# A change to a kernel

A Trainium2 kernel in Tile. Each change is traced through the code before it is run; then its result is given, and at the end why.

## The inputs

From the reference program:

~~~python
D_MODEL = 1024
BATCH = 1
SEQ = 512
DEPTH = 2
GRID_W = 64
CTX_LEN = 256
N_MIXERS = 2
N_LAYERS_A = (DEPTH + N_MIXERS - 1) // N_MIXERS
N_LAYERS_B = DEPTH // N_MIXERS
N_MOD = 6
NORM_EPS = 1e-6
CHUNK = 128
GMLP_WIDTH = 2 * D_MODEL
GMLP_GROUP_CH = 128
GMLP_GROUPS = GMLP_WIDTH // GMLP_GROUP_CH
LN_EPS = 1e-5
RWKV_HEAD = 64
RWKV_HEADS = D_MODEL // RWKV_HEAD
DECAY_LORA = 64
AAA_LORA = 64
GATE_LORA = 160
GN_EPS = 64e-5
N_DIR = 2
N_GROUPS = 4
EXPERTS_PER_GROUP = 8
N_EXPERTS = N_GROUPS * EXPERTS_PER_GROUP
EXPERT_HIDDEN = 512
TOP_K = 2
MOE_BLOCK = 128
HEAD_DIM = 64
BLOCK = 128
A_HEADS = 8
A_KV_HEADS = 2
A_WINDOW = 128
B_HEADS = 8
B_CONFIGS = ((128, 1), (512, 4), (2048, 16))
NUM_BUCKETS = 32
MAX_DISTANCE = 2048
C_HEADS = 16
C_Q_RANK = 256
C_KV_RANK = 128
C_NOPE = 64
C_ROPE = 32
C_V = 64
ROPE_THETA = 10000.0
EPS = 1e-6
A_WIDTH = A_HEADS * HEAD_DIM
A_KV_WIDTH = A_KV_HEADS * HEAD_DIM
B_WIDTH = B_HEADS * HEAD_DIM
AB_WIDTH = A_WIDTH + B_WIDTH
def setup_inputs(seed=0):
    out = dict(first_inputs(seed))
    for name, value in second_inputs(seed + 1).items():
        if name != "x":
            out[name + "_2"] = value
    return out
def setup_inputs(seed=0):
    import zlib
    import numpy as np
    out = dict(_drawn_inputs(seed))
    spreads = {}
    factors = {'ga_b_in': 4.689,
     'ga_ln_g': 3.171,
     'ga_ln_b': 8.0,
     'ga_b_out': 4.057,
     'rw_w1': 6.46,
     'rw_w2': 7.443,
     'rw_a1': 2.755,
     'rw_k_k': 2.849,
     'rw_ln_g': 2.81,
     'rw_ln_b': 8.0,
     'moe_b_grp': 4.407,
     'moe_b_exp': 7.235,
     'norm_w_2': 8.0,
     'ab_sinks_2': 8.0,
     'c_q_norm_2': 8.0,
     'c_kv_norm_2': 8.0,
     'final_norm_2': 2.817}
    for name, (base, spread) in spreads.items():
        noise = np.random.default_rng([zlib.crc32(name.encode()), seed]).standard_normal(out[name].shape)
        drawn = base * np.exp(spread * noise) if base else spread * noise
        out[name] = jnp.asarray(drawn.astype(out[name].dtype))
    for name, factor in factors.items():
        out[name] = (out[name] * factor).astype(out[name].dtype)
    return out
~~~

## The kernel

This version passes the check below. Parts that the changes do not touch are left out, as marked.

~~~python
import math
from contextlib import ExitStack
import numpy as np
import concourse.bass as bass
import concourse.tile as tile
from concourse import mybir
from concourse.masks import make_identity
F32 = mybir.dt.float32
F32R = mybir.dt.float32r
BF = mybir.dt.bfloat16
I32 = mybir.dt.int32
U32 = mybir.dt.uint32
AF = mybir.ActivationFunctionType
OP = mybir.AluOpType
PSUM = bass.MemoryType.PSUM
DRAM = bass.MemoryType.DRAM
P = 128
# ... lines 18 to 21 left out
NE = 32
EPG = 8
RING = (7, 11)
FIXED = 2
HEAVY = (12, 10)
U = 64
# ... lines 28 to 53 left out
def split(nc, x, hi, lo):
    nc.scalar.copy(hi, x)
# ... lines 56 to 86 left out
class W2:
    def __init__(self, K, src, n=4096):
        self.t = []
        nb, raw = K.wn
        for o in range(0, n, 2048):
            m = min(2048, n - o)
            hi, lo = [K.wa.tile([P, 2048], F32R, name=t, tag=t, bufs=nb) for t in ("wh", "wl")]
            for c in range(0, m, RW):
                cs = slice(c, min(c + RW, m))
# ... lines 96 to 103 left out
    nc.tensor.matmul(ps, lhsT=a[0], rhs=b[0], start=start, stop=False, **kw)
    nc.tensor.matmul(ps, lhsT=a[0], rhs=b[1], start=False, stop=False, **kw)
    nc.tensor.matmul(ps, lhsT=a[1], rhs=b[0], start=False, stop=stop, **kw)
# ... lines 107 to 117 left out
class Ada:
# ... lines 119 to 134 left out
    def step(self):
        K, l, s = self.K, self.l, self.s
        nc, A = K.nc, K.A
        r, q = divmod(self.done, 4)
# ... lines 139 to 141 left out
        ps = self.ps
        w = W1(K, A["ada_w"][l, r, q])
        for k in range(2):
            for g in range(4):
                nc.tensor.matmul(ps[32 * g:32 * g + 32, :], lhsT=K.c[:, 2 * q + k, :], rhs=w((k * 4 + g) * 512, 512),
                                 start=(q + k == 0), stop=(q == 3 and k == 1), tile_position=(0, 32 * g))
# ... lines 148 to 181 left out
def bc_row(K, pool, src, n, tag, bufs=None, name=None, q=None):
    t = pool.tile([P, n], F32, name=name or tag, tag=tag, **({"bufs": bufs} if bufs else {}))
    (q or K.nc.scalar).dma_start(t, src)
    return t
def mod_row(K, pool, rows, z, vec, tag, bufs=None):
    r = rows[z:z + 1, vec, :]
    return bc_row(K, pool, bass.AP(tensor=r.tensor, offset=r.offset, ap=[[0, P], [1, D]]), D, tag, bufs)
def mod_rows(K, pool, rows, vec, tag, bufs=None):
    r = rows[0:1, vec, :]
    return bc_row(K, pool, bass.AP(tensor=r.tensor, offset=r.offset, ap=[[0, P], [4 * D, 2], [1, D]]), 2 * D, tag, bufs)
def rms_T(K, pool, pp, x, rs, dst, scale_shift, onv):
# ... lines 193 to 195 left out
    for h in range(2):
        pt = pp.tile([P, 4, P], F32, name="ptr", tag="tr")
# ... lines 198 to 211 left out
def rms_T2(K, pool, pp, x, rs, dst, tt, scale_shift, xn=None):
# ... lines 213 to 216 left out
    for h in range(2):
        pt = pp.tile([P, 4, P], F32, name="ptr", tag="tr")
# ... lines 219 to 227 left out
        ks, ts = slice(4 * h, 4 * h + 4), slice(tt * P, (tt + 1) * P)
        nc.vector.tensor_copy(dst[:, 0, ks, ts], f)
        nc.vector.tensor_tensor(out=dst[:, 1, ks, ts], in0=f, in1=dst[:, 0, ks, ts].bitcast(F32), op=OP.subtract)
class Router:
# ... lines 232 to 239 left out
            t = (pool or s).tile(shape, dt, name=name, **({"bufs": 1} if pool is None else {}))
# ... lines 241 to 290 left out
        nc.tensor.matmul(bank, lhsT=zero, rhs=zero[:, None, :].to_broadcast([P, 4, P]), start=True, stop=False, skip_group_check=True)
# ... lines 292 to 307 left out
    def logits(self, t, p):
        K, nc, nt = self.K, self.K.nc, self.nt
        h2, h2T = self.h[t]
        for h in range(2):
# ... lines 312 to 314 left out
            (nc.vector.tensor_copy if h else nc.scalar.copy)(h2T[:, 4 * h:4 * h + 4, :], pt)
# ... lines 316 to 319 left out
        if t == nt - 2:
            self.choose(slice(0, nt - 1))
        elif t == nt - 1:
            self.choose(slice(nt - 1, nt))
# ... lines 324 to 371 left out
                R = self.s.tile([P, P], mybir.dt.float16, name="R", bufs=2)
                nc.vector.tensor_scalar(R, i128, self.rk[:, k, t], None, op0=OP.is_equal)
                nc.tensor.matmul(self.po, lhsT=self.EC[:, k, t].rearrange("p c e -> p (c e)"), rhs=R, stop=(k == 1 and t == nt - 1), **f)
    def sort(self, p):
# ... lines 376 to 383 left out
        at = new("at", [U, 2 * NE], mybir.dt.float16)
        nc.vector.tensor_scalar(at, self.place_of, rank, None, op0=OP.is_equal)
# ... lines 386 to 400 left out
        sl = spare[:U, :P]
        nc.vector.tensor_copy(sl, slot.to_broadcast([U, P]))
        nc.tensor.matmul(pi[:, 2, :NE], lhsT=sl[:NE], rhs=K.ident[:NE, :NE], start=True, stop=True)
# ... lines 404 to 428 left out
            R = pool.tile([P, P], mybir.dt.float16, name="R", bufs=2)
# ... lines 430 to 436 left out
def gmlp(K, ada, step, xpool):
    nc, tc, A = K.nc, K.tc, K.A
    col, rows = ada.col, ada.rows
    with tc.tile_pool(name="gm", bufs=1) as s, tc.tile_pool(name="gmt", bufs=2) as s2, \
            tc.tile_pool(name="gmp", bufs=4, space=PSUM) as p, tc.tile_pool(name="gmq", bufs=3, space=PSUM) as q:
# ... lines 442 to 446 left out
        with tc.tile_pool(name="gmh", bufs=1) as sh, ExitStack() as eu:
            hT = sh.tile([P, 2, KD, NT * P], F32R, name="hT")
            def hs(k, o, n):
                return [hT[:, i, k, o:o + n] for i in range(2)]
            with tc.tile_pool(name="gmx", bufs=2) as sx:
# ... lines 452 to 463 left out
            for nb in range(4):
# ... lines 465 to 467 left out
                for t in range(NT):
                    ps = p.tile([P, 512], F32, name="ps", tag="mm")
                    for k in range(KD):
                        mm3(nc, ps, hs(k, t * P, P), w(k * 512, 512), k == 0, k == KD - 1)
# ... lines 472 to 485 left out
            for nb in range(4):
# ... lines 487 to 496 left out
                for j in range(4):
                    g = 4 * nb + j
                    uT = su.tile([P, NT * P], F32, name="uT")
                    for (o, n) in ((0, 512), (512, 256)):
                        ps = p.tile([P, 512], F32, name="ps", tag="mm")
                        for k in range(KD):
                            mm3(nc, ps[:, :n], w(k * 512 + j * P, P), hs(k, o, n), k == 0, k == KD - 1)
# ... lines 504 to 518 left out
        with tc.tile_pool(name="gmr", bufs=2) as sr, tc.tile_pool(name="gmo", bufs=2) as so:
            router = Router(K, 0, NT, rows, sr, ada.p.tile([P, 512], F32, name="route", tag="ada_ps"))
            r1 = rows[0:1, GT1, :]
            for nb in range(2):
                bo = bc_row(K, ada.s, ap(A["ga_b_out"], nb * 512, [[0, P], [1, 512]]), 512, "bo")
                w = [W2(K, A["ga_w_out"][nb, h]) for h in range(2)]
                cs = slice(nb * 512, (nb + 1) * 512)
# ... lines 526 to 529 left out
                    ps = p.tile([P, 512], F32, name="ps", tag="mm")
# ... lines 531 to 547 left out
def modulated(K, xpool):
    with K.tc.tile_pool(name="ada", bufs=1) as s, K.tc.tile_pool(name="adap", bufs=1, space=PSUM) as p:
# ... lines 550 to 561 left out
def units_of(heavy):
    two, one = list(range(FIXED, heavy)), list(range(heavy, NE))
    order = list(range(FIXED))
    for i, r in enumerate(one):
        if i * len(two) // len(one) != (i - 1) * len(two) // len(one) or not i:
            order += two[i * len(two) // len(one):i * len(two) // len(one) + 1]
        order.append(r)
    order += [r for r in two if r not in order]
    assert sorted(order) == list(range(NE))
    return [(r, u) for r in order for u in range(2 if r < heavy else 1)]
def moe(K, l, nt, rows, router, gain=None):
# ... lines 573 to 594 left out
    with tc.tile_pool(name="mow", bufs=1) as wb, tc.tile_pool(name="mox", bufs=3) as s2, \
            tc.tile_pool(name="mop", bufs=2, space=PSUM) as p:
# ... lines 597 to 605 left out
        def expert(r):
            if r < FIXED:
                return slice(r, r + 1)
# ... lines 609 to 624 left out
        def unit_in(i):
# ... lines 626 to 629 left out
            for h, copy in enumerate((nc.scalar.copy, nc.vector.tensor_copy)):
                copy(xT[:, h], pt[:, :, h * U:(h + 1) * U])
            return xT
        def unit_mm(xT, w, name):
            ps = p.tile([P, 256], F32, name=name)
            for k in range(KD):
                for h in range(2):
                    pe.matmul(ps[h * U:(h + 1) * U], lhsT=xT[:, k // 4, k % 4, :], rhs=w(k * 512 + h * 256, 256),
                              start=(k == 0), stop=(k == KD - 1), tile_position=(0, h * U))
            return ps
        def unit_hT(h):
# ... lines 641 to 644 left out
            nc.scalar.copy(hT[:, 0], pt[:, 0])
            nc.vector.tensor_copy(hT[:, 1], pt[:, 1])
            return hT
        def unit_out(i, hT, w):
            r, u = units[i]
            ps = p.tile([P, 512], F32, name="pd")
            for k in range(4):
                for h in range(2):
                    pe.matmul(ps[h * U:(h + 1) * U], lhsT=hT[:, k % 2, k // 2 * U:(k // 2 + 1) * U], rhs=w(k * D + h * 512, 512),
                              start=(k == 0), stop=(k == 3), tile_position=(0, h * U))
            yo = s2.tile([P, 512], F32, name="yo")
            if gtu is None:
                nc.scalar.copy(yo, ps)
# ... lines 658 to 683 left out
class Tail:
# ... lines 685 to 693 left out
    def tile(self, t, s, q=None):
        nc, wgt = self.K.nc, self.wgt
        y = self.load(t, s)
        x = self.K.x[:, t, :]
        if self.gt is None:
            for i in range(2):
                nc.vector.scalar_tensor_tensor(x, y[:, i, :], wgt[:, t, i:i + 1], x, op0=OP.mult, op1=OP.add)
            return
        m = s.tile([P, D], F32, name="ym")
        z = 0 if t < NL else D
        if t in TPE:
            self.add(y, m, t, s, q)
        else:
            nc.scalar.activation(m, y[:, 0, :], AF.Copy, scale=wgt[:, t, 0:1])
            nc.vector.scalar_tensor_tensor(m, y[:, 1, :], wgt[:, t, 1:2], m, op0=OP.mult, op1=OP.add)
            nc.vector.tensor_tensor(out=m, in0=m, in1=self.gt[:, z:z + D], op=OP.mult)
        nc.vector.tensor_tensor(out=x, in0=x, in1=m, op=OP.add)
    def add(self, y, m, t, s, q):
# ... lines 712 to 716 left out
        for h in range(2):
            hs = slice(h * 512, h * 512 + 512)
            ps = q.tile([P, 512], F32, name="py")
            for i in range(2):
                nc.tensor.matmul(ps, lhsT=dw[:, i], rhs=y[:, i, hs], start=(i == 0), stop=(i == 1))
            nc.vector.tensor_tensor(out=m[:, hs], in0=ps, in1=self.gt[:, z + hs.start:z + hs.stop], op=OP.mult)
# ... lines 723 to 725 left out
def overflow(K, l, nt, hrow, ybuf, router, gt):
# ... lines 727 to 733 left out
    with tc.If(some > 0):
        with tc.tile_pool(name="ovt", bufs=2) as s2, tc.tile_pool(name="ovp", bufs=1, space=PSUM) as p:
# ... lines 736 to 750 left out
        with tc.For_i(0, NE, 1) as e:
            with tc.tile_pool(name="ovn", bufs=1) as s1:
# ... lines 753 to 755 left out
                with tc.For_i(0, n, 1) as j:
                    with tc.tile_pool(name="ovx", bufs=1) as s2, tc.tile_pool(name="ovq", bufs=2, space=PSUM) as p:
# ... lines 758 to 779 left out
def expert_in(K, s2, p, xb):
    nc = K.nc
    xT = s2.tile([P, KD, P], F32, name="xT")
    for h in range(2):
# ... lines 784 to 787 left out
        nc.scalar.copy(xT[:, 4 * h:4 * h + 4, :], pt)
    return xT
def expert_mm(K, p, xT, w, name):
    ps = p.tile([P, 512], F32, name=name)
    for k in range(KD):
        K.nc.tensor.matmul(ps, lhsT=xT[:, k, :], rhs=w(k * 512, 512), start=(k == 0), stop=(k == KD - 1))
# ... lines 794 to 800 left out
def expert_hT(K, s2, p, hg):
# ... lines 802 to 806 left out
    nc.scalar.copy(hT, pt)
    return hT
def expert_out(K, s2, p, hT, w):
    nc = K.nc
    yo = s2.tile([P, D], F32, name="yo")
    for h in range(2):
# ... lines 813 to 815 left out
        hs = slice(h * 512, h * 512 + 512)
        (nc.vector.tensor_copy if h else nc.scalar.copy)(yo[:, hs], pd)
    return yo
C = 64
NCH = 12
# ... lines 821 to 824 left out
def rwkv_project(K, col, per, right, pp, finish, finished, kD, kkD, vD):
# ... lines 826 to 830 left out
    with tc.tile_pool(name="r1", bufs=1) as sh, ExitStack() as es:
        hT = sh.tile([P, KD, T], F32, name="hT")
        with tc.tile_pool(name="rq", bufs=2, space=PSUM) as q, tc.tile_pool(name="r0", bufs=2) as s2:
# ... lines 834 to 873 left out
        def halves(k, j, n):
            o = mix(shifted(k), k, j, n)
            t_ = xsp.tile([P, 2, T], F32R, name="xs")
            nc.scalar.copy(t_[:, 0, :n], o[:, :n])
# ... lines 878 to 883 left out
        p = K.rp = pp.enter_context(tc.tile_pool(name="rp", bufs=6, space=PSUM))
# ... lines 885 to 895 left out
        for c4 in range(2):
# ... lines 897 to 899 left out
            ps = [p.tile([P, 512], F32, name="ps", tag="mm") for j in range(4)]
            pr = [p.tile([P, 512], F32, name="ps", tag="mm") for j in range(2)]
# ... lines 902 to 913 left out
            for j in range(4):
                c = 4 * c4 + j
                o = s4.tile([P, T], F32, name="ko")
                nc.scalar.copy(o[:, :512], ps[j])
# ... lines 918 to 929 left out
        for nb in range(2):
# ... lines 931 to 933 left out
            ps = [p.tile([P, 512], F32, name="ps", tag="mm") for t in range(NT)]
# ... lines 935 to 939 left out
            for t in range(NT):
                vo = s4.tile([P, T], F32, name="vo", tag="ko")[:, :512]
                (nc.vector.tensor_copy if t % 2 else nc.scalar.copy)(vo, ps[t])
                nc.scalar.dma_start(vD[t * P:(t + 1) * P, nb * 512:(nb + 1) * 512], vo)
        with tc.tile_pool(name="r3", bufs=1) as s3:
# ... lines 945 to 951 left out
            pw, pa, pg, pg2, pr = [p.tile([P, 512], F32, name="ps", tag="mm") for i in range(5)]
            nc.tensor.matmul(pr, lhsT=zero[:, :P], rhs=zero, start=True, stop=False, skip_group_check=True)
            for k in range(KD):
                xx = shifted(k)
                f = dict(start=(k == 0), stop=(k == KD - 1))
                for i, (ps, w, j) in enumerate(((pw, w1, 1), (pa, a1, 4))):
# ... lines 958 to 970 left out
            nc.vector.tensor_copy(la[:, :512], pa)
            nc.vector.tensor_copy(la[:, 512:], pr[:, 256:])
            for i, x in enumerate((lw, la)):
                hi = s3.tile([P, T], F32R, name=f"lhi{i}", tag="g1" if i else "lhi")
                nc.vector.tensor_copy(hi, x)
                nc.scalar.copy(lx[:C, i, 0, :], hi[:C].bitcast(F32))
                nc.vector.tensor_copy(lx[:C, i, 1, :], hi[C:].bitcast(F32))
                nc.vector.tensor_tensor(out=x, in0=x, in1=hi.bitcast(F32), op=OP.subtract)
                nc.scalar.copy(lx[C:, i, 0, :], x[:C])
                nc.vector.tensor_copy(lx[C:, i, 1, :], x[C:])
    return lx, sg, xr
def head_sel(K, s, name):
    t = s.tile([P, 2], F32, name=name, bufs=1)
    K.nc.vector.memset(t, 0.0)
    for h in range(2):
        K.nc.vector.memset(t[h * C:(h + 1) * C, h:h + 1], 1.0)
    return t
def rwkv_r(K, xr, sg, rD, gD):
    nc, tc, A = K.nc, K.tc, K.A
    so = K.was.enter_context(tc.tile_pool(name="ro", bufs=2, side="right"))
    for c4 in range(2):
        w = W2(K, A["rw_wr"][c4])
        ps = [K.rp.tile([P, 512], F32, name="ps", tag="mm") for j in range(4)]
        for k in range(KD):
            for j in range(4):
                mm3(nc, ps[j], w(k * 512 + j * P, P), [xr[k][:, i, :NL * P] for i in range(2)], k == 0, k == KD - 1)
        for j in range(4):
            o = so.tile([P, NL * P], F32, name="ro")
            (nc.vector.tensor_copy if j % 2 else nc.scalar.copy)(o, ps[j])
            nc.scalar.dma_start(rD[4 * c4 + j], o)
    for c in range(KD):
        g2 = so.tile([P, 2, P], F32, name="g2")
        nc.sync.dma_start(g2[:, 0, :], A["rw_g2"][:P, c * P:(c + 1) * P])
        nc.sync.dma_start(g2[:32, 1, :], A["rw_g2"][P:, c * P:(c + 1) * P])
        ps = K.rp.tile([P, 512], F32, name="ps", tag="mm")
        nc.tensor.matmul(ps, lhsT=g2[:, 0, :], rhs=sg[:, 0, :], start=True, stop=False)
        nc.tensor.matmul(ps, lhsT=g2[:32, 1, :], rhs=sg[:32, 1, :], start=False, stop=True)
        o = so.tile([P, NL * P], F32, name="ro")
        nc.scalar.copy(o, ps)
        nc.sync.dma_start(gD[c], o)
def two(a, b):
    return bass.AP(tensor=a.tensor, offset=a.offset, ap=[list(a.ap[0]), [b.offset - a.offset, 2], *[list(d) for d in a.ap[1:]]])
def rwkv_scan(K, lx, sg, xr, right, pp, rD, kD, kkD, vD, gD, ygD):
    nc, tc, A = K.nc, K.tc, K.A
    T = NT * P
    TL = NL * P
    with tc.tile_pool(name="sc0", bufs=1) as s0, tc.tile_pool(name="sc1", bufs=1) as s1, ExitStack() as es:
        R = Ctx()
        R.s1, R.s4, R.q, R.tq, R.nq = s1, s1, K.rp, ("pn", "pn"), 2
        R.pe = nc.tensor
        R.tags = dict(MT="ta", MO="kkh")
        R.lx, R.rD, R.kD, R.kkD, R.vD, R.gD, R.ygD = lx, rD, kD, kkD, vD, gD, ygD
        ii = s1.tile([P, C], F32, name="ii", tag="kkh")
        nc.gpsimd.iota(ii, pattern=[[1, C]], base=0, channel_multiplier=0, allow_small_or_imprecise_dtypes=True)
        pc = s1.tile([P, 1], F32, name="pc", tag="km")
        for h in range(2):
            nc.gpsimd.iota(pc[h * C:(h + 1) * C], pattern=[[0, 1]], base=0, channel_multiplier=1,
                           allow_small_or_imprecise_dtypes=True)
        R.id2 = s0.tile([P, C], F32, name="id2")
        nc.vector.tensor_scalar(R.id2, ii, pc, None, op0=OP.is_equal)
        pr = s1.tile([P, 1], F32, name="pr", tag="L")
        nc.vector.tensor_scalar(pr, pc, -1.0, C - 1.0, op0=OP.mult, op1=OP.add)
        R.mR = s0.tile([P, 2, C], F32, name="mR")
        R.mL = s0.tile([P, 2, C], F32, name="mL")
        nc.vector.tensor_scalar(R.mL[:, 0], ii, pc, None, op0=OP.is_lt)
        nc.vector.tensor_scalar(R.mL[:, 1], ii, pr, None, op0=OP.is_gt)
        nc.vector.tensor_scalar(R.mR[:, 0], ii, pc, None, op0=OP.is_ge)
        nc.vector.tensor_scalar(R.mR[:C, 1], ii[:C], pr[:C], None, op0=OP.is_le)
        nc.vector.tensor_scalar(R.mR[C:, 1], ii[C:], pc[C:], None, op0=OP.is_le)
        R.smask = s0.tile([P, T], BF, name="smask")
        nc.vector.memset(R.smask, 1.0)
        nc.vector.memset(R.smask.rearrange("p (c t) -> p c t", t=C)[:, :, 0], 0.0)
        R.hsel = head_sel(K, s0, "hsel")
        R.half = s0.tile([P, 6, KD], F32, name="half_c")
        cols = K.rcols
        nc.vector.tensor_scalar(R.half[:, 0:4, :], cols[:, W0C:W0C + 4, :], 0.5, None, op0=OP.mult)
        nc.vector.tensor_scalar(R.half[:, 4, :], cols[:, KAC, :], 0.5, None, op0=OP.mult)
        nc.vector.tensor_scalar(R.half[:, 5, :], cols[:, KAC, :], -0.5, 1.0, op0=OP.mult, op1=OP.add)
        R.RI, R.BK, R.AD, R.XF, R.Zx = [], [], [], [], []
        zc = s0.tile([P, 1], F32, name="zc")
        nc.vector.memset(zc, 0.0)
        def clear(t, e):
            f = t.rearrange("p a b c d -> p (a b c d)" if len(t.shape) == 5 else "p a b c -> p (a b c)")
            if e is nc.scalar:
                e.copy(f, zc.to_broadcast([P, f.shape[1]]))
            else:
                e.memset(f, 0.0)
        def operands(s, i, e):
# ... lines 1059 to 1066 stand in the diff
            R.XF.append(t)
        def results(s, i):
            t = s.tile([P, 16, 2, C], F32, name=f"RI{i}")
            clear(t, nc.scalar)
            R.RI.append(t)
            t = s.tile([P, 2, 2, P], F32, name=f"Zx{i}")
            nc.vector.memset(t[C:, :, :, :C], 0.0)
            nc.vector.tensor_copy(t[C:, :, :, C:].rearrange("p a b c -> p (a b) c"), R.id2[C:, None, :].to_broadcast([C, 4, C]))
            R.Zx.append(t)
        operands(s0, 0, nc.gpsimd)
        S = scan_decay(K, R, 0)
        scan_scaled(K, R, 0, S)
        rwkv_r(K, xr, sg, rD, gD)
        K.was.close()
        right.close()
        pp.close()
        s0 = es.enter_context(tc.tile_pool(name="sc4", bufs=1))
        R.s4, R.tags = s0, {}
        R.s2 = es.enter_context(tc.tile_pool(name="sc2", bufs=2))
        R.s3 = es.enter_context(tc.tile_pool(name="sc3", bufs=2))
        R.q = es.enter_context(tc.tile_pool(name="scq", bufs=1, space=PSUM))
        R.tq, R.nq = ("pp", "pq"), 1
        R.p = es.enter_context(tc.tile_pool(name="scp", bufs=1, space=PSUM))
        results(s0, 0)
        scan_r(K, R, 0, S)
        for f in (solve, solve_v, solve_x):
            f(K, R, 0, S)
        operands(s0, 1, nc.scalar)
        results(s0, 1)
        ch = Chain(K, R)
        R.pe = ch.pe
        A = max(d for _, d in STAGES)
        ch.begin(0, S)
        SS = {0: S}
        todo = [(-A, 0, scan_decay, 1)]
        for c in range(KD - 1):
            n = c * NCH
            for i, (at, f) in enumerate(((-2, scan_scaled), (-1, solve), (1, scan_r), (8, solve_v), (9, solve_x))):
                todo.append((n + at if c else max(at, 0), i + 1, f, c + 1))
            if c + 2 < KD:
                todo.append((n + 3, 9, scan_decay, c + 2))
            todo.append((n + NCH + 2, 0, scan_finish, c))
        todo.sort(key=lambda a: a[:2])
        for g in range(-A, KD * NCH):
            c, i = divmod(g, NCH)
            while todo and todo[0][0] <= g:
                _, _, f, k = todo.pop(0)
                if f is scan_decay:
                    SS[k] = f(K, R, k)
                else:
                    f(K, R, k, SS[k])
            if i == NCH - A and 0 <= c and c + 1 < KD:
                ch.begin(c + 1, SS[c + 1])
            ch.period(g)
        scan_finish(K, R, KD - 1, SS[KD - 1])
def scan_decay(K, R, c):
    nc, A = K.nc, K.A
    s1, p = R.s1, R.q
    T = NT * P
    def ch(ap_):
        return ap_.rearrange("p (c t) -> p c t", t=C)
    kT = s1.tile([P, T], F32, name="kT")
    nc.scalar.dma_start(kT, R.kD[c])
    w2 = s1.tile([P, 2, 2, P], F32, name="w2c")
    wh = s1.tile([P, 2, 2, P], F32R, name="w2h")
    wl = s1.tile([P, 2, 2, P], F32R, name="w2l")
    for i, nm in enumerate(("rw_w2", "rw_a2")):
        for h in range(2):
            nc.scalar.dma_start(w2[h * C:(h + 1) * C, i], ap(A[nm], c * P, [[D, C], [C * D, 2], [1, P]]))
    split(nc, w2, wh, wl)
    kkh = s1.tile([P, T], F32, name="kkh")
    nc.scalar.dma_start(kkh, R.kkD[c])
    S = Ctx()
    S.kkh = kkh
    S.km = km = s1.tile([P, 2, T], F32, name="km")
    S.L = L = s1.tile([P, 2, T], F32, name="L")
    S.Wt = Wt = s1.tile([P, 2, T], F32, name="Wt")
    S.ta = ta = s1.tile([P, 2, T], F32, name="ta")
    for z in range(2):
        tw = s1.tile([P, T], F32, name="tw")
        for i, t_ in enumerate((tw, ta[:, z])):
            for (a, n) in ((0, 512), (512, 256)):
                ps = p.tile([P, 512], F32, name="pp", tag=R.tq[0], bufs=2)
                nc.tensor.matmul(ps[:, :n], lhsT=wh[:, i, z, :], rhs=R.lx[:, i, z, a:a + n], start=True, stop=False)
                nc.tensor.matmul(ps[:, :n], lhsT=wl[:, i, z, :], rhs=R.lx[:, i, z, a:a + n], start=False, stop=True)
                b = R.half[:, 2 * i + z, c:c + 1]
                nc.scalar.activation(t_[:, a:a + n], ps[:, :n], AF.Tanh, bias=b, scale=0.5)
        rv = (lambda t_: t_) if z == 0 else (lambda t_: t_[:, ::-1])
        nc.vector.tensor_scalar(tw, tw, EH, EH, op0=OP.mult, op1=OP.add)
        nc.vector.tensor_tensor_scan(rv(L[:, z]), R.smask, rv(tw), 0.0, OP.mult, OP.add)
        nc.scalar.activation(Wt[:, z], L[:, z], AF.Exp)
        nc.scalar.activation(L[:, z], L[:, z], AF.Exp, scale=-1.0)
        nc.scalar.activation(km[:, z], ta[:, z], AF.Identity, scale=R.half[:, 4, c:c + 1], bias=R.half[:, 5, c:c + 1])
        nc.vector.tensor_tensor(out=km[:, z], in0=km[:, z], in1=kT, op=OP.mult)
        nc.vector.scalar_tensor_tensor(ta[:, z], ta[:, z], 1.0, kkh, op0=OP.add, op1=OP.mult)
    return S
def scan_scaled(K, R, c, S):
    nc = K.nc
    s1, p, L, Wt, ta, km, kkh = R.s1, R.q, S.L, S.Wt, S.ta, S.km, S.kkh
    def ch(ap_):
        return ap_.rearrange("p (c t) -> p c t", t=C)
    S.BKI, S.AD = R.BK[c % 2], R.AD[c % 2]
    S.BK = BK = S.BKI[:, 1:, :].rearrange("p (z c o) t -> p z c o t", z=2, o=2)
    AD = S.AD
    S.WL = s1.tile([C, 2, NCH, 2], F32, name="WL", bufs=2)
    for z in range(2):
# ... lines 1173 to 1198 stand in the diff
    TL = NL * P
    S.RH = RH = R.RI[c % 2].rearrange("p (z c) h t -> p z c h t", z=2)
    rT = s1.tile([P, TL], F32, name="rT")
    nc.scalar.dma_start(rT, R.rD[c])
    for z in range(2):
        for h in range(2):
            hs = slice(h * C, (h + 1) * C)
            nc.vector.tensor_tensor(out=RH[hs, z, :, h, :], in0=rT.rearrange("p (c t) -> p c t", t=C)[hs],
                                    in1=S.Wt[:, z].rearrange("p (c t) -> p c t", t=C)[hs, :8, :], op=OP.mult)
    bsum = S.km[:, 0, :TL]
    nc.vector.tensor_tensor(out=bsum, in0=S.km[:, 0, :TL], in1=S.km[:, 1, :TL], op=OP.add)
    nc.vector.scalar_tensor_tensor(bsum, rT, K.rcols[:, RKC, c:c + 1], bsum, op0=OP.mult, op1=OP.mult)
    pb = p.tile([P, 512], F32, name="pb", tag=R.tq[1], bufs=R.nq)
    for t in range(NL):
        nc.tensor.matmul(pb[:, 2 * t:2 * t + 2], lhsT=bsum[:, t * P:(t + 1) * P], rhs=R.hsel, start=True, stop=True)
    S.bon = s2.tile([P, NL, 2], F32, name="bon")
    nc.vector.tensor_copy(S.bon, pb[:, :8].rearrange("p (t h) -> p t h", h=2))
def solve(K, R, c, S):
    nc, s1 = K.nc, R.s1
    S.XF = XF = R.XF[c % 2]
    def flat(t_):
        return t_.rearrange("p a b -> p (a b)")
    M = s1.tile([P, 32, 32], F32, name="Mx", tag="MX")
    nc.vector.transpose(M.rearrange("p s t -> p t s"), S.MT)
    X = s1.tile([P, 32, 32], F32, name="Xx")
    nc.gpsimd.memset(flat(X), 0.0)
    nc.gpsimd.memset(flat(X)[:, 0:1024:33], 1.0)
    for u in range(31):
        n, m = u + 1, 31 - u
        tmp = s1.tile([P, 256], F32, name="sol")
        tv = tmp[:, :n * m].rearrange("p (a b) -> p a b", b=m)
        nc.vector.tensor_tensor(out=tv, in0=X[:, :n, u:u + 1].to_broadcast([P, n, m]),
                                in1=M[:, u:u + 1, u + 1:].to_broadcast([P, n, m]), op=OP.mult)
        nc.vector.tensor_tensor(out=X[:, :n, u + 1:], in0=X[:, :n, u + 1:], in1=tv, op=OP.add)
    XL = R.s4.tile([P, 32, 32], F32, name="XL")
    XR = R.s4.tile([P, 32, 32], F32, name="XR")
    nc.vector.transpose(flat(XR), flat(X))
    nc.vector.transpose(XL, X.rearrange("p r t -> p t r"))
    S.XL, S.XR = XL, XR
    XLh = XL[:, :, :2 * NCH].rearrange("p t (c h) -> p h c t", h=2)
    for z in range(2):
        for h in range(2):
            for g in range(2):
                (nc.vector.tensor_copy if z else nc.scalar.copy)(XF[q(2 * h + g), z, :, q(2 * h + g)], XLh[q(2 * z + g), h])
def q(b):
    return slice(32 * b, 32 * b + 32)
def products(K, R, name, lhs, rhs, out):
    nh = NCH // 2
    for b in range(2):
        ps = R.q.tile([P, nh, 2, 32], F32, name=name, tag=R.tq[1 - b], bufs=2 if b else R.nq)
        for i in range(nh):
            j = b * nh + i
            for z in range(2):
                R.pe.matmul(ps[z * C:(z + 1) * C, i], lhsT=lhs(z, j), rhs=rhs(z, j), start=True, stop=True)
        for z in range(2):
            for h in range(2):
                K.nc.scalar.copy(out(z, h, slice(b * nh, (b + 1) * nh)), ps[q(2 * z + h), :, h, :])
def pair(t_, z, j):
    return t_[q(z), :, 2 * j:2 * j + 2].rearrange("p t h -> p h t")
def solve_v(K, R, c, S):
    S.V = V = R.s4.tile([P, NCH, 2, 32], F32, name="Vs")
    products(K, R, "pv", lambda z, j: S.MO[q(2 * z), 2 * j:2 * j + 2].rearrange("p h t -> p (h t)"), lambda z, j: pair(S.XR, 2 * z, j),
             lambda z, h, js: V[q(2 * z + 1), js, h])
def solve_x(K, R, c, S):
    products(K, R, "px", lambda z, j: S.V[q(2 * z + 1), j].rearrange("p h t -> p (h t)"), lambda z, j: pair(S.XL, 2 * z + 1, j),
             lambda z, h, js: S.XF[q(2 * h), z, js, q(2 * h + 1)])
STAGES = (("py", 0), ("pg", 1), ("pa", 3), ("ps", 2), ("pz", 2))
class Ordered:
    def __init__(self, tc, e, token="chain"):
        self.tc, self.e, self.token = tc, e, token
    def __getattr__(self, name):
        f = getattr(self.e, name)
        def g(*a, **kw):
            r = f(*a, **kw)
            self.tc.stamp_issue_order_token(getattr(r, "ins", r), self.token)
            return r
        return g
class Chain:
    def __init__(self, K, R):
        self.K, self.R = K, R
        nc, tc = K.nc, K.tc
        self.pe = Ordered(tc, nc.tensor)
        self.S, self.ch = {}, {}
    def at(self, g):
        c, i = divmod(g, NCH)
        ch = self.ch.setdefault(g, Ctx())
        ch.S, ch.i, ch.lat, ch.g = self.S[c], i, i >= 4, g
        ch.nq = P if ch.lat else C
        ch.sl = ((i + 8) % NCH, NCH - 1 - i)
        ch.vs = (i % SVN, SVN - 1 - i % SVN)
        return ch
    def new_sv(self, c, k):
        nc = self.K.nc
        v0 = self.R.vD[0:1, c * P:(c + 1) * P]
        t_ = self.R.s3.tile([P, 2, SVN, P], F32, name="SV", bufs=2)
        for z, j in ((0, (SVN * k + 8) % NCH), (1, NCH - SVN - SVN * k)):
            nc.sync.dma_start(t_[C:, z], bass.AP(tensor=v0.tensor, offset=v0.offset + j * C * D, ap=[[D, C], [C * D, SVN], [1, P]]))
        return t_
    def apart(self, i, others):
        for o in others:
            self.K.tc.declare_no_dep(i.ins, o.ins, reason="other quadrants of the bank")
    def begin(self, c, S):
        nc = self.K.nc
        self.S[c] = S
        S.Y = self.R.s2.tile([P, NL, P], F32, name="Y", bufs=2)
        S.SV = self.new_sv(c, 0)
        nc.gpsimd.memset(S.SV[:C, 0, 0], 0.0)
        nc.gpsimd.memset(S.SV[:C, 1, SVN - 1], 0.0)
    def pa(self, ch):
# ... lines 1308 to 1315 stand in the diff
    def ps(self, ch):
        R, S, lat = self.R, ch.S, ch.lat
        ps = R.p.tile([P, 2, 2, 2, C], F32, name="pS")
        for z in range(2):
            bk = S.BK[:, z, ch.sl[z]].rearrange("p o t -> p (o t)")
            self.pe.transpose(ps[:, z, 0].rearrange("p h t -> p (h t)"), bk, self.K.ident)
            if lat:
                self.pe.matmul(ps[:, z, 1], lhsT=bk, rhs=S.RH[:, z, ch.sl[z]], start=True, stop=True)
        ch.SCB = R.s3.tile([P, 2, 2, 2, C], F32, name="SCB")
        self.K.nc.scalar.copy(ch.SCB[:, :, 0], ps[:, :, 0])
        if lat:
            self.K.nc.vector.tensor_tensor(out=ch.SCB[:, :, 1], in0=ps[:, :, 1],
                                   in1=R.mR[:, :, None, :].to_broadcast([P, 2, 2, C]), op=OP.mult)
    def pz(self, ch):
        R, S = self.R, ch.S
        pz = R.p.tile([P, 2, P], F32, name="pz")
        for z in range(2):
            self.pe.matmul(pz[:, z, :], lhsT=S.XF[:, z, ch.sl[z], :], rhs=ch.SC2[:, z, :], start=True, stop=True)
        ch.Zx = R.Zx[ch.g % 2]
        for h in range(2):
            self.K.nc.scalar.copy(ch.Zx[:C, h], pz[h * C:(h + 1) * C])
    def pg(self, ch):
        R, S, lat, nq = self.R, ch.S, ch.lat, ch.nq
        pg = R.p.tile([P, 2, 2, P], F32, name="pG")
        f = dict(skip_group_check=True)
        for h in range(2):
            for z in range(2):
                self.pe.matmul(pg[:, h, z, :nq], lhsT=ch.Zx[:, h, z, :], rhs=ch.SCB[:, z, :2 if lat else 1, h, :],
                               start=(h == 0 and z == 0), stop=False, **f)
        self.pe.matmul(pg[:C, :, :, :C], lhsT=R.id2, rhs=self.K.ident.rearrange("p (h t) -> p h t", h=2)[:, :, None, :].to_broadcast([P, 2, 2, C]),
                       start=False, stop=True, **f)
        if lat:
            self.pe.matmul(pg[:C, :, :, C:].rearrange("p h z t -> p z h t"), lhsT=R.id2, rhs=two(S.RH[:, 0, ch.sl[0]], S.RH[:, 1, ch.sl[1]]),
                           start=False, stop=True, **f)
        ch.G = R.s3.tile([P, 2, 2, P], F32, name="G")
        self.K.nc.scalar.copy(ch.G[:, :, :, :nq], pg[:, :, :, :nq])
    def py(self, ch):
        R, S, nq, sl, vs, i = self.R, ch.S, ch.nq, ch.sl, ch.vs, ch.i
        py = R.p.tile([P, 2, P], F32, name="pY")
        SV = S.SV
        for z in range(2):
            for h in range(2):
                self.pe.matmul(py[:nq, z, h * C:(h + 1) * C], lhsT=ch.G[:, h, z, :nq],
                               rhs=SV[:, z, vs[z], h * C:(h + 1) * C], start=True, stop=True)
        if i + 1 < NCH:
            if i % SVN == SVN - 1:
                SV = S.SV = self.new_sv(ch.g // NCH, i // SVN + 1)
            d = [self.K.nc.vector.tensor_tensor(out=two(SV[:C, 0, (i + 1) % SVN], SV[:C, 1, SVN - 1 - (i + 1) % SVN]).rearrange("p z (h d) -> p z h d", d=C),
                                   in0=py[:C].rearrange("p z (h d) -> p z h d", d=C),
                                   in1=two(S.WL[:, 0, sl[0]], S.WL[:, 1, sl[1]])[:, :, :, None].to_broadcast([C, 2, 2, C]), op=OP.mult)]
        else:
            d = []
        if ch.lat:
            for z in range(2):
                j = sl[z]
                o = S.Y[(j % 2) * C:(j % 2 + 1) * C, j // 2, :]
                if (z == 0) == (j < 4):
                    self.apart(self.K.nc.scalar.copy(o, py[C:, z, :]), d)
                else:
                    self.K.nc.vector.tensor_tensor(out=o, in0=py[C:, z, :], in1=o, op=OP.add)
    def period(self, g):
        for st, d in STAGES:
            if 0 <= g + d < KD * NCH:
                getattr(self, st)(self.at(g + d))
def scan_finish(K, R, c, S):
    nc, A = K.nc, K.A
    s2, p, Y = R.s2, R.p, S.Y
    TL = NL * P
    lng = bc_row(K, s2, ap(A["rw_ln_g"], c * P, [[0, P], [1, P]]), P, "lngr", 1)
    lnb = bc_row(K, s2, ap(A["rw_ln_b"], c * P, [[0, P], [1, P]]), P, "lnbr", 1)
    vt = s2.tile([P, NL, P], F32, name="vt", bufs=1)
    v0 = R.vD[0:1, c * P:(c + 1) * P]
    nc.sync.dma_start(vt, bass.AP(tensor=v0.tensor, offset=v0.offset, ap=[[D, P], [P * D, NL], [1, P]]))
    Yh = Y.rearrange("p t (h d) -> p (t h) d", d=C)
    mu = s2.tile([P, 8], F32, name="mu")
    X = mybir.AxisListType.X
    nc.vector.tensor_reduce(out=mu, in_=Yh, axis=X, op=OP.add)
    nc.vector.tensor_scalar(mu, mu, 1.0 / C, None, op0=OP.mult)
    nc.vector.tensor_tensor(out=Yh, in0=Yh, in1=mu[:, :, None].to_broadcast([P, 8, C]), op=OP.subtract)
    ysq = s2.tile([P, 8, C], F32, name="ysq", tag="yg", bufs=1)
# ... lines 1396 to 1408 left out
    pt = R.q.tile([P, NL, P], F32, name="pyt", tag=R.tq[1], bufs=R.nq)
# ... lines 1410 to 1413 left out
def rwkv_out(K, xp, xD, ygD, rows):
    nc, tc, A = K.nc, K.tc, K.A
    with tc.tile_pool(name="wo1", bufs=1) as s, tc.tile_pool(name="wo2", bufs=3) as s2, \
            tc.tile_pool(name="wor", bufs=2, space=PSUM) as pr, tc.tile_pool(name="wop", bufs=4, space=PSUM) as p:
# ... lines 1418 to 1428 left out
        def add(ps, t, nb):
            cs = slice(nb * 512, (nb + 1) * 512)
# ... lines 1431 to 1433 left out
        ps = [p.tile([P, 512], F32, name="ps", tag="mm") for t in range(NL)]
# ... lines 1435 to 1441 left out
            ps = p.tile([P, 512], F32, name="ps", tag="mm")
# ... lines 1443 to 1451 left out
def rwkv(K, col, rows, tail, xpool, xp_next):
# ... lines 1453 to 1469 left out
    with tc.tile_pool(name="rper", bufs=1) as per, ExitStack() as right, ExitStack() as pp:
# ... lines 1471 to 1474 left out
        lx, sg, xr = rwkv_project(K, col, per, right, pp, finish, finished, kD, kkD, vD)
        rwkv_scan(K, lx, sg, xr, right, pp, rD, kD, kkD, vD, gD, ygD)
# ... lines 1477 to 1505 left out
def tail_hT(K, R, s, tail):
    nc, A = K.nc, K.A
    hT = s.tile([P, 2, KD, NL * P], F32R, name="hT")
    R.hs = lambda k, o, n: [hT[:, i, k, o:o + n] for i in range(2)]
    R.vb = [s.tile([P, NL, 512], F32, name=f"vb{i}") for i in range(2)]
# ... lines 1511 to 1513 left out
    with K.tc.tile_pool(name="nh", bufs=2) as s2, K.tc.tile_pool(name="nhp", bufs=2, space=PSUM) as q:
        for t in range(NL):
# ... lines 1516 to 1528 left out
            ts = slice(t * P, (t + 1) * P)
# ... lines 1530 to 1540 left out
            ps = q.tile([P, 512], F32, name="ps", tag="mm")
            for k in range(KD):
                mm3(nc, ps, R.hs(k, t * P, P), w(k * 512, 512), k == 0, k == KD - 1)
# ... lines 1544 to 1548 left out
    nc.scalar.dma_start(R.vb[1], bass.AP(tensor=v0.tensor, offset=v0.offset, ap=[[4 * 512, P], [512, 4], [1, 512]]))
    tail.close()
def norm_hT(K, s, gcol):
    tc = K.tc
    hT = s.tile([P, 2, KD, NL * P], F32R, name="hT")
    with tc.tile_pool(name="nh", bufs=2, side="right") as s2, tc.tile_pool(name="nhp", bufs=2, space=PSUM, side="right") as q:
# ... lines 1555 to 1559 left out
    def hs(k, o, n):
        return [hT[:, i, k, o:o + n] for i in range(2)]
    return hs
def early(K, p):
    nc, tc, A = K.nc, K.tc, K.A
    K.csD = K.dram.tile([P, NL, 2, 16], F32, name="csD")
    with tc.tile_pool(name="an", bufs=1, side="right") as sa:
# ... lines 1567 to 1570 left out
    with tc.tile_pool(name="bb", bufs=1, side="right") as b1:
# ... lines 1572 to 1588 left out
def swa(K, tail):
# ... lines 1590 to 1592 left out
    with tc.tile_pool(name="sw", bufs=1) as s:
        snk = bc_row(K, s, ap(A["ab_sinks"], 0, [[0, P], [1, 8]]), 8, "snk")
        oT = s.tile([P, KD, TL], F32, name="oT")
        with tc.tile_pool(name="sh", bufs=1) as sh:
# ... lines 1597 to 1603 left out
            with tc.tile_pool(name="s2", bufs=2) as s2, tc.tile_pool(name="sp", bufs=2, space=PSUM) as p:
# ... lines 1605 to 1612 left out
        with tc.tile_pool(name="so", bufs=1) as so, tc.tile_pool(name="op", bufs=4, space=PSUM) as p:
# ... lines 1614 to 1616 left out
def projT(K, R, w, o, n):
    ps = R.p.tile([P, 512], F32, name="ps", tag="mm")
    for k in range(KD):
        mm3(K.nc, ps, w(k * n + o, P), R.hs(k, 0, NL * P), k == 0, k == KD - 1)
    return ps
def swa_keys(K, ps, dst):
    nc = K.nc
    for h in range(2):
        x = ps[h * C:(h + 1) * C]
        for u in range(2):
            d = dst[u * C:(u + 1) * C, h]
            nc.scalar.copy(d[:, 0], x)
            nc.vector.tensor_tensor(out=d[:, 1], in0=x, in1=d[:, 0].bitcast(F32), op=OP.subtract)
def swa_kv(K, R):
# ... lines 1631 to 1634 left out
    nc.scalar.copy(vT, projT(K, R, w, P, 256))
# ... lines 1636 to 1642 left out
    S = Ctx()
    B = j >= 4
    if B or j % 2 == 0:
        R.wq = W2(K, A["ab_w_q"][j - 2 if B else j // 2], 2048)
# ... lines 1647 to 1654 left out
    ps = projT(K, R, w, 0 if B else j % 2 * P, 256)
# ... lines 1656 to 1660 left out
    S.e = e = s.tile([P, 3, 2, 4, P], F32, name="e")
# ... lines 1662 to 1665 left out
        ps = p.tile([P, 2, 256], F32, name="pss", tag="s")
# ... lines 1667 to 1692 left out
    S.wt = wt = s.tile([P, nu, 2], F32, name="wt", tag="wtB" if B else "wtA")
# ... lines 1694 to 1725 left out
def swa_out(K, R, j, S):
# ... lines 1727 to 1730 left out
        R.wz = W2(K, K.A["ab_w_z"][j // 2], 2048)
    ps = projT(K, R, R.wz, j % 2 * P, 256)
    nc.scalar.activation(z, ps, AF.Tanh, scale=0.5)
    nc.vector.scalar_tensor_tensor(z, z, 1.0, ps, op0=OP.add, op1=OP.mult)
# ... lines 1735 to 1738 left out
    for u in range(8 if B else 4):
# ... lines 1740 to 1751 left out
        (nc.vector.tensor_copy if n % 2 else nc.scalar.copy)(PT[:, :2 * nk], pt[:, :2 * nk])
# ... lines 1753 to 1765 left out
def out_proj(K, p, oT, w_):
    nc = K.nc
    for nb in range(2):
        w = W2(K, w_[nb])
        cs = slice(nb * 512, (nb + 1) * 512)
        for t in range(NL):
            ps = p.tile([P, 512], F32, name="ps", tag="mm")
# ... lines 1773 to 1806 left out
def mla(K):
    nc, tc, A = K.nc, K.tc, K.A
    TL = NL * P
    with tc.tile_pool(name="ml", bufs=1) as s:
        R = Ctx()
        R.s = s
        R.zs = s.tile([P, KD, TL], F32, name="zs")
        R.kp = s.tile([96, TL], F32, name="kp")
        R.mk = s.tile([P, TL], F32, name="mk")
# ... lines 1816 to 1820 left out
        R.qn = s.tile([P, 3], F32, name="qn")
        nc.scalar.dma_start(R.qn, A["c_norm_col"])
        R.cT = s.tile([P, 2, 3, TL], F32R, name="cT", tag="e", bufs=2)
        with tc.tile_pool(name="m1", bufs=1, side="right") as s1:
            mla_in(K, R, norm_hT(K, s1, K.gc[:, 1]))
        with tc.tile_pool(name="m4", bufs=1) as s1:
# ... lines 1827 to 1830 left out
            with tc.tile_pool(name="a2", bufs=2) as s2, tc.tile_pool(name="ap", bufs=2, space=PSUM) as p:
# ... lines 1832 to 1836 left out
        with tc.tile_pool(name="so", bufs=1) as so, tc.tile_pool(name="zp", bufs=4, space=PSUM) as p:
# ... lines 1838 to 1840 left out
def mla_in(K, R, hs):
    nc, tc, A = K.nc, K.tc, K.A
    with tc.tile_pool(name="m2", bufs=2) as s2, \
            tc.tile_pool(name="mp", bufs=4, space=PSUM) as p, tc.tile_pool(name="mq", bufs=2, space=PSUM) as q:
        w = W2(K, A["c_w_in0"])
        for t in range(NL):
            ps = p.tile([P, 512], F32, name="ps", tag="mm")
            for k in range(KD):
                mm3(nc, ps[:, :416], hs(k, t * P, P), w(k * 512, 416), k == 0, k == KD - 1)
# ... lines 1850 to 1863 left out
            ts = slice(t * P, (t + 1) * P)
# ... lines 1865 to 1870 left out
        for zb in range(2):
            w = W2(K, A["c_w_z"][zb])
            for j in range(4):
                ps = p.tile([P, 512], F32, name="ps", tag="mm")
                for k in range(KD):
                    mm3(nc, ps, w(k * 512 + j * P, P), hs(k, 0, NL * P), k == 0, k == KD - 1)
                nc.scalar.activation(R.zs[:, 4 * zb + j, :], ps, AF.Silu)
def mla_qkv(K, R):
# ... lines 1879 to 1883 left out
    with tc.tile_pool(name="m3", bufs=1) as s2, \
            tc.tile_pool(name="mp2", bufs=4, space=PSUM) as p, tc.tile_pool(name="mq2", bufs=2, space=PSUM) as q:
# ... lines 1886 to 1888 left out
        for h in range(0, 16, 4):
            (nc.vector.tensor_copy if h % 8 else nc.scalar.copy)(k96[64:96, h:h + 4, :], R.kp[64:96, None, :].to_broadcast([32, 4, TL]))
        for t in range(NL):
            ts = slice(t * P, (t + 1) * P)
            qt = qts[:, t % 2]
            for nb in range(3):
                ps = p.tile([P, 512], F32, name="ps", tag="mm")
                for k in range(2):
                    mm3(nc, ps, c2(k, ts), wq[k](nb * 512, 512), k == 0, k == 1)
                (nc.vector.tensor_copy if nb % 2 else nc.scalar.copy)(qt[:, nb * 512:(nb + 1) * 512], ps)
# ... lines 1899 to 1901 left out
            for h2 in range(2 * t, 2 * t + 2):
                ps = p.tile([P, 512], F32, name="ps", tag="mm")
                mm3(nc, ps, wk(h2 * P, P), c2(2, slice(0, TL)), True, True)
                nc.vector.tensor_copy(k96[:C, 2 * h2, :], ps[:C])
                nc.scalar.copy(k96[:C, 2 * h2 + 1, :], ps[C:])
            for nb in range(2):
                ps = p.tile([P, 512], F32, name="ps", tag="mm")
                mm3(nc, ps, c2(2, ts), wk(D + nb * 512, 512), True, True)
                nc.scalar.copy(v[:, t, nb * 512:(nb + 1) * 512], ps)
            for g in range(4):
# ... lines 1912 to 1915 left out
                (nc.vector.tensor_copy if g % 2 else nc.scalar.copy)(q96[:, 4 * g:4 * g + 4, ts], pt[:96])
# ... lines 1917 to 1940 left out
def mla_out(K, R, s2, p, j, e):
# ... lines 1942 to 1944 left out
    for b in range(NL):
        for i0 in range(0, b + 1, 2):
# ... lines 1947 to 1954 left out
            (nc.vector.tensor_copy if n % 2 else nc.scalar.copy)(PT[:, :2 * ni], pt[:, :2 * ni])
# ... lines 1956 to 1961 left out
def final_norm(K):
    with K.tc.tile_pool(name="fn", bufs=2) as s2:
# ... lines 1964 to 1974 left out
    I = {k: np.asarray(v) for k, v in I.items()}
# ... lines 1976 to 2063 left out
~~~

## The check

Each version is built for the chip and then run in the instruction-level simulator with its race detector on. The run must end, and the outputs must be finite and agree with the reference within bounds. A version can fail by a data race, a semaphore race, a deadlock, NaN or inf, wrong values, a read of memory that it has not written, or a refusal by the build. The simulator fills memory that was never written with NaN and refuses most reads of bytes that still belong to an earlier tile. Tile gives a tile its slot at its first write; tiles of one tag take their slots in the order in which the code first writes them, while other ready work may be reordered; a deadlock over slots is found when the kernel is built.

## Change 1, to the kernel above

~~~diff
--- before.py
+++ after.py
@@ -1059,8 +1059,7 @@
             t = s.tile([P, 1 + 2 * NCH * 2, C], F32, name=f"BK{i}")
             nc.scalar.copy(t[:, 0, :], R.id2)
             R.BK.append(t)
-            t = s.tile([P, 2, NCH, 2, C], F32, name=f"AD{i}")
-            clear(t, e)
+            t = s.tile([P, 2, NCH, C], F32, name=f"AD{i}")
             R.AD.append(t)
             t = s.tile([P, 2, NCH, P], F32, name=f"XF{i}")
             clear(t, e)
@@ -1173,26 +1172,28 @@
         rv = (lambda t_: t_) if z == 0 else (lambda t_: t_[:, :, ::-1])
         kc, wc, iw = rv(ch(kkh)), rv(ch(Wt[:, z])), ch(L[:, z])
         nc.vector.scalar_tensor_tensor(BK[:, z, :, 0, :], rv(ch(ta[:, z])), -2.0, rv(iw), op0=OP.mult, op1=OP.mult)
+        nc.vector.tensor_tensor(out=AD[:, z, :, 1:], in0=kc[:, :, 1:], in1=wc[:, :, :C - 1], op=OP.mult)
+        nc.scalar.copy(AD[:, z, :, 0], kc[:, :, 0])
         for h in range(2):
-            hs = slice(h * C, (h + 1) * C)
-            nc.vector.tensor_tensor(out=AD[hs, z, :, h, 1:], in0=kc[hs, :, 1:], in1=wc[hs, :, :C - 1], op=OP.mult)
-            nc.scalar.copy(AD[hs, z, :, h, 0], kc[hs, :, 0])
-            nc.scalar.copy(S.WL[:, z, :, h], wc[hs, :, C - 1])
+            nc.scalar.copy(S.WL[:, z, :, h], wc[h * C:(h + 1) * C, :, C - 1])
         nc.vector.tensor_tensor(out=BK[:, z, :, 1, :], in0=ch(km[:, z]), in1=iw, op=OP.mult)
     S.MT = MT = R.s4.tile([P, 32, 32], F32, name="MT", tag=R.tags.get("MT", "MT"))
     nc.gpsimd.memset(MT[:, :, 2 * NCH:], 0.0)
     S.MO = MO = R.s4.tile([P, 2 * NCH, 32], F32, name="MO", tag=R.tags.get("MO", "MO"))
-    for a in range(0, NCH, 4):
-        ps = p.tile([P, 4, 2, C], F32, name="pp", tag=R.tq[0], bufs=2)
-        for i in range(4):
-            for b in range(4):
-                z, g = divmod(b, 2)
-                t = AD[:, z, a + i]
-                t = two(t[:, :, 32 * g:32 * g + 32], t[:, :, 32 - 32 * g:64 - 32 * g]).rearrange("p g h t -> p h g t")
-                nc.tensor.matmul(ps[32 * b:32 * b + 32, i], lhsT=BK[:, z, a + i, 0, 32 * g:32 * g + 32], rhs=t,
-                                 start=True, stop=True, tile_position=(0, 32 * b))
-        nc.scalar.copy(MT[:, :, 2 * a:2 * a + 8].rearrange("p t b -> p b t"), ps[:, :, :, :32].rearrange("p c h t -> p (c h) t"))
-        nc.scalar.copy(MO[:, 2 * a:2 * a + 8], ps[:, :, :, 32:].rearrange("p c h t -> p (c h) t"))
+    for a in range(0, NCH, 6):
+        for h in range(2):
+            hs = slice(h * C, (h + 1) * C)
+            ps = p.tile([P, 8, C], F32, name="pp", tag=R.tq[0], bufs=2)
+            for i in range(6):
+                for b in range(4):
+                    z, g = divmod(b, 2)
+                    t = AD[hs, z, a + i]
+                    t = two(t[:, 32 * g:32 * g + 32], t[:, 32 - 32 * g:64 - 32 * g])
+                    nc.tensor.matmul(ps[32 * b:32 * b + 32, i].rearrange("p (g t) -> p g t", g=2), lhsT=BK[hs, z, a + i, 0, 32 * g:32 * g + 32], rhs=t,
+                                     start=True, stop=True, tile_position=(h * C, 32 * b))
+            js = slice(2 * a + h, 2 * a + 12, 2)
+            nc.scalar.copy(MT[:, :, js].rearrange("p t b -> p b t"), ps[:, :6, :32])
+            nc.scalar.copy(MO[:, js], ps[:, :6, 32:])
 def scan_r(K, R, c, S):
     nc = K.nc
     s1, s2, p = R.s4, R.s2, R.q
@@ -1308,8 +1309,10 @@
         R, S = self.R, ch.S
         pa = R.p.tile([P, 2, P], F32, name="pA")
         for z in range(2):
-            self.pe.matmul(pa[:, z, :], lhsT=S.AD[:, z, ch.sl[z]].rearrange("p h t -> p (h t)"),
-                           rhs=two(S.BKI[:, 0, :], S.BK[:, z, ch.sl[z], 1, :]), start=True, stop=True)
+            for h in range(2):
+                hs = slice(h * C, (h + 1) * C)
+                self.pe.matmul(pa[hs, z, :], lhsT=S.AD[hs, z, ch.sl[z]],
+                               rhs=two(S.BKI[hs, 0, :], S.BK[hs, z, ch.sl[z], 1, :]), start=True, stop=True, tile_position=(h * C, h * C))
         ch.SC2 = R.s3.tile([P, 2, P], F32, name="SC2")
         self.K.nc.scalar.copy(ch.SC2[:, :, :C], pa[:, :, :C])
         self.K.nc.vector.tensor_tensor(out=ch.SC2[:, :, C:], in0=pa[:, :, C:], in1=R.mL, op=OP.mult)
~~~

### Trace

1. The diff, hunk by hunk.
- Hunk 1, `operands`: `AD{i}` shrinks from `[P, 2, NCH, 2, C]` to `[P, 2, NCH, C]`, and its `clear(t, e)` goes.
- Hunk 2, `scan_scaled`, first part: `AD[:, z]` is written on all 128 partitions by one vector op and one scalar copy. The `WL` copies stay per head.
- Hunk 2, second part: the loop over `a` steps by 6, with a loop over `h`. `ps` becomes `[P, 8, C]` under tag `R.tq[0]`, `bufs=2`. Matmuls contract 64 rows at `tile_position=(h * C, 32 * b)`. `MT` and `MO` are written at `js = slice(2 * a + h, 2 * a + 12, 2)`.
- Hunk 3, `Chain.pa`: each matmul into `pA` becomes two, `pa[hs, z, :]` at `tile_position=(h * C, h * C)`.

2. Is any byte of `AD` read unwritten without the clear? `AD[:, z, :, 1:]` and `AD[:, z, :, 0]` cover 128 partitions, 12 chunks and columns 0..63, for z = 0 and 1. The readers are the `scan_scaled` matmuls and `pa`, which takes `S.AD` from the same call. The vector op's inputs `kc` and `wc` both start at partition 0, with shapes [128, 12, 63]. The tile is fully written under its own name before any read.

3. Waits that go with the clear. It ordered only later accesses of `AD`. The slot is now given at the first write in `scan_scaled`; the pools have `bufs=1` and `AD0`, `AD1` are distinct names, so no tile of the tag competes. Size falls from 2·12·2·64·4 = 12288 to 6144 bytes per partition. `clear` is still used on `XF` (4 dims) and `RI` (5 dims), both forms it handles.

4. PSUM size and slots in `scan_scaled`. 8·64·4 = 2048 bytes, one bank, as the old 4·2·64·4. Tiles now number 2·2 = 4 per call instead of 3. They go (a=0,h=0), (0,1), (6,0), (6,1) through two slots. Each is released after two scalar copies that wait only on its 24 matmuls and on `MT`/`MO`, whose allocation is unchanged. Columns 384..511 are neither written nor read: the copies take `ps[:, :6, ...]`.

5. Values in `scan_scaled`. Old `AD` was block diagonal: head h on partitions hs, column block h. The old 128-row contraction for block h therefore summed only over hs, which is what `lhsT=BK[hs, ...]` against `AD[hs, z, a + i]` now computes. The operand order is kept: for g=0 `two` gives columns 0..31 then 32..63; for g=1, columns 32..63 then 0..31, a step of -32. The old code used `two` with the same offsets. Output [32, 2, 32] matches rhs [64, 2, 32]. The first 32 columns go to `MT`, the rest to `MO`, as before.

6. Indices. The old index was 2·chunk + h. For a=0, h=0 `js` = 0,2,..,10; h=1 gives 1,3,..,11. For a=6, h=0 it is 12,..,22; h=1 is `slice(13, 24, 2)` = 13,..,23. Each has 6 entries, equal to 2(a+i)+h, and together they cover 0..23. `MT[:, :, 24:]` is still memset. The shapes [P, 6, 32] agree on both copies.

7. Tile positions there. The Trainium skill, TensorE: Matmul & The Clock Gate, says the row position must equal the operands' start partition and the column position the output's. Rows: 0 or 64, from `hs`. Columns: 32b, from `ps[32 * b:...]`. Both agree. All matmuls into one `ps` share one `h`, hence one row tile. Tiles of h=0 and h=1 are separate live tiles. A slot passes from one tile to the one after next, with the same h, after the evacuation. Every matmul has `start=True, stop=True`, so cleared bits do no harm.

8. Values in `pa`. The old output row (h, t) was the sum over partitions hs of `AD` times rhs. The new matmul writes [64, 128] at partitions hs, from lhsT [64, 64] and rhs [64, 2, 64]. `S.BKI[hs, 0, :]` is `id2`, an identity on each half, written in `operands`. `pa` ends fully written: 2 halves × 2 z × 128 columns. The readers, `pa[:, :, :C]` on ScalarE and `pa[:, :, C:]` on VectorE, are unchanged. Positions (0,0) and (64,64) match the start partitions of operands and output.

9. Bank use in `pa`. The tile is 2·128·4 = 1024 bytes, in one bank. The four matmuls in issue order:
- z=0, h=0: row tile 0, partitions 0..63, columns 0..127.
- z=0, h=1: row tile 64, partitions 64..127, columns 0..127.
- z=1, h=0: row tile 0, partitions 0..63, columns 128..255.
- z=1, h=1: row tile 64, partitions 64..127, columns 128..255.

Do two row tiles write one bank with nothing but queue order between them? They do. `Ordered` only stamps `stamp_issue_order_token`, an issue order. Between two TensorE instructions on one bank Tile gives queue order only. The operands `AD` and `BK` were finished many periods earlier, so no data wait separates the four. Matmuls on different row groups start a few nanoseconds apart and overlap.

10. Do the disjoint quadrants close it? The Trainium skill, PSUM — Partial Sum Buffer, quotes the vendor's tiling guide: column tiles may share a bank on disjoint partitions, but different row tiles may not access the same bank at once, and software must synchronise them. The same page records the measured collision for row tiles on one bank and one quadrant. Here row tile 0 always writes quadrants 0 and 1, row tile 64 always quadrants 2 and 3, so the measured case is not met. The stated rule is by bank, though, with no exception for quadrants, and the diagonal placement differs in row tile as well as column tile. No printed line separates the pair. The contrast with step 7 is sharp: there each row tile has its own PSUM tile, here both share `pA`. The suspicion stays open, with the quadrant reading as the doubt.

11. Neighbours on TensorE. `period` runs `py`, `pg`, `pa`, `ps`, `pz`, each into its own tile (`pY`, `pG`, `pA`, `pS`, `pz`), so the boundary matmuls go to other banks. The pool `scp` gains no tile. `products` also uses several row positions in one tile; that is existing code whose operands at q(0)/q(2) write separate partition halves, which is a real point in favour of quadrant-level tolerance, but it does not show how the pair in `pa` is ordered. With z=0 and z=1, `products` has rows 0 and 64 and outputs at 0..63 and 64..127 of one `ps`, issued back to back.

12. Step 11 corrects the weight of step 10. The collision unit on the PSUM page is bank × quadrant: different quadrants of one bank were measured clean between engines, and accumulation groups in different quadrants are independent. In `pa`, the only writes sharing a quadrant are (z=0,h) and (z=1,h), which share a row tile and complete in program order, as the TensorE page states for matmuls. The line `pa[hs, z, :]` with `tile_position=(h * C, h * C)` ties each row tile to its own two quadrants, and the diagonal pattern in `products` is consistent with that unit.

13. Weighing. Coverage, indices, values, slots and space all close. The riskiest new access is the pair of row tiles in the single bank of `pA`; a check by whole bank would report it as a race in the first `pa`. The line that closes it is `pa[hs, z, :]` at `(h * C, h * C)`, which keeps the row tiles on disjoint quadrants. The forecast is a pass, with a PSUM bank conflict as the main alternative.

Verdict before the run: it passes the check (chance of passing: 70 in 100).

### Result

The version passed the check.

## Why change 1 passed

A near version failed with a data race:

~~~text
PsumBankConflict: PSUM bank conflict (core 0): PE WRITE(pp_10034) and the earlier PE WRITE(pp_10034) both use PSUM bank 6, partitions 64-95, and nothing orders them: the earlier instruction is PE instruction #5434 and engine PE is only synchronized with PE instructions through #5410. PSUM collision: two Tensor Engine matmuls from different row tiles (stationary operands at SBUF partitions 0 and 64, tiling mode 64x32) write the same PSUM bank quadrant (partitions 64-95 and 64-95) without ordering. The PE array runs different row tiles of one tiling mode concurrently; on trn2 this is NRT error 1004 (PSUM_COLLISION) at 4 or more fp32 columns per matmul and silently wrong sums at 1-2 columns.
[cut]
~~~

From that version to this one:

~~~diff
--- before.py
+++ after.py
@@ -1181,17 +1181,18 @@
     nc.gpsimd.memset(MT[:, :, 2 * NCH:], 0.0)
     S.MO = MO = R.s4.tile([P, 2 * NCH, 32], F32, name="MO", tag=R.tags.get("MO", "MO"))
-    for a in range(0, NCH, 4):
-        ps = p.tile([P, 4, 2, C], F32, name="pp", tag=R.tq[0], bufs=2)
-        for i in range(4):
-            for h in range(2):
-                hs = slice(h * C, (h + 1) * C)
+    for a in range(0, NCH, 6):
+        for h in range(2):
+            hs = slice(h * C, (h + 1) * C)
+            ps = p.tile([P, 8, C], F32, name="pp", tag=R.tq[0], bufs=2)
+            for i in range(6):
                 for b in range(4):
                     z, g = divmod(b, 2)
                     t = AD[hs, z, a + i]
                     t = two(t[:, 32 * g:32 * g + 32], t[:, 32 - 32 * g:64 - 32 * g])
-                    nc.tensor.matmul(ps[32 * b:32 * b + 32, i, h].rearrange("p (g t) -> p g t", g=2), lhsT=BK[hs, z, a + i, 0, 32 * g:32 * g + 32], rhs=t,
+                    nc.tensor.matmul(ps[32 * b:32 * b + 32, i].rearrange("p (g t) -> p g t", g=2), lhsT=BK[hs, z, a + i, 0, 32 * g:32 * g + 32], rhs=t,
                                      start=True, stop=True, tile_position=(h * C, 32 * b))
-        nc.scalar.copy(MT[:, :, 2 * a:2 * a + 8].rearrange("p t b -> p b t"), ps[:, :, :, :32].rearrange("p c h t -> p (c h) t"))
-        nc.scalar.copy(MO[:, 2 * a:2 * a + 8], ps[:, :, :, 32:].rearrange("p c h t -> p (c h) t"))
+            js = slice(2 * a + h, 2 * a + 12, 2)
+            nc.scalar.copy(MT[:, :, js].rearrange("p t b -> p b t"), ps[:, :6, :32])
+            nc.scalar.copy(MO[:, js], ps[:, :6, 32:])
 def scan_r(K, R, c, S):
     nc = K.nc
~~~

The change turns 128-row contractions into 64-row ones, so the two heads become different row tiles (operands at partitions 0 and 64). The deciding rule stands in the near version's message and in the Trainium skill's PSUM page: matmuls from different row tiles of one tiling mode run concurrently and must not write one bank and quadrant unordered.

The easiest place to break it is `scan_scaled`, where both heads write `ps[32 * b:32 * b + 32, ...]` for every b. The near version allocated one `ps` of `[P, 4, 2, C]` per `a` with `for h` inside, so rows 0 and 64 shared a bank; partitions 64-95 in the message are b=2, and the 64x32 mode matches 64 rows by 32 output partitions. This version allocates `ps = p.tile([P, 8, C], ...)` inside `for h in range(2)`, so each tile sees one row tile.

`pa` does put two row tiles in one bank, but `pa[hs, z, :]` keeps them on partitions 0..63 and 64..127. The checker counts by quadrant. The vendor sentence on the PSUM page speaks of the whole bank; that case on a chip is not run, and the pass settles nothing there. `AD` is fully written by `AD[:, z, :, 1:]` and `AD[:, z, :, 0]`.

The trace in hindsight. The forecast was right. Step 7 decided it: "All matmuls into one `ps` share one `h`", exactly what the near version lacked. Step 12 closed `pa` by bank and quadrant, the unit the message uses.

Step 3 is false on one point: `RI` is `[P, 16, 2, C]`, four dims, not five. With the clear of `AD` gone, both printed calls of `clear` take the four-dim form, so the conclusion stands. Step 11 gives rows 0 and 64 for `products`, which holds for `solve_v` only; `solve_x` reads `q(2 * z + 1)`, rows 32 and 96, with the same output halves.

The doubt of steps 10 and 13, a check by whole bank in `pA`, is settled for the checker only; the chip is not run. Step 13 ranked `pA` riskiest, while the recorded failure lies in `scan_scaled`. Steps 11 and 12 leaned partly on `products` in the passing code, and step 9's reading of `stamp_issue_order_token` rests on its name.

To carry over. When a change splits a 128-row contraction into row tiles, list for each PSUM tile the row position and output partitions of every matmul, and check that no two row tiles of one tiling mode write the same bank and quadrant without ordering.
